# A change to a kernel

A Trainium2 kernel in Tile. Each change is traced through the code before it is run; then its result is given, and at the end why.

## The inputs

From the reference program:

~~~python
D_MODEL = 1024
BATCH = 1
SEQ = 512
DEPTH = 1
DEC_BATCH = 1
DEC_SEQ = 64
PAST_LEN = 128
CHUNK = 64
Q_BLOCK = 128
EPS = 1e-6
NEG = -1e30
D_MLSTM = D_MODEL
H_M = 4
DH_M = D_MLSTM // H_M
CONV_W = 4
H_A = 8
NOPE = 128
ROPE = 64
V_DIM = 128
Q_LORA = 384
KV_LORA = 256
D_ATT = H_A * V_DIM
ROPE_THETA = 10000.0
ATT_SCALE = (NOPE + ROPE) ** -0.5
SPLITS = (D_MLSTM, D_MLSTM, H_M, H_M, D_MLSTM, D_MLSTM, Q_LORA, KV_LORA, ROPE, D_ATT, D_MODEL, D_MODEL)
N_IN = D_MLSTM * 4 + H_M * 2 + Q_LORA + KV_LORA + ROPE + D_ATT + D_MODEL * 2
kernel_name = "mlstm_mla_gated_hybrid_stream_step"
_drawn_inputs = setup_inputs
def setup_inputs(seed: int = 0) -> dict:
    key = jax.random.key(seed)
    ks = jax.random.split(key, 32)
    f32 = jnp.float32
    def nrm(k, shape, scale):
        return jax.random.normal(k, shape, f32) * scale
    def gain(k, shape):
        return 1.0 + 0.02 * jax.random.normal(k, shape, f32)
    b_i = nrm(ks[0], (DEPTH, H_M), 0.1)
    b_f = jnp.linspace(3.0, 6.0, H_M, dtype=f32)[None, :] + nrm(ks[1], (DEPTH, H_M), 0.1)
    return {
        "x_prompt": nrm(ks[2], (BATCH, SEQ, D_MODEL), 1.0),
        "x_sample": nrm(ks[3], (DEC_BATCH, DEC_SEQ, D_MODEL), 1.0),
        "cache_ckv": nrm(ks[4], (DEPTH, DEC_BATCH, PAST_LEN, KV_LORA), 1.0),
        "cache_kr": nrm(ks[5], (DEPTH, DEC_BATCH, PAST_LEN, ROPE), 1.0),
        "state_conv": nrm(ks[6], (DEPTH, DEC_BATCH, CONV_W - 1, D_MLSTM), 1.0),
        "state_C": nrm(ks[7], (DEPTH, DEC_BATCH, H_M, DH_M, DH_M), 0.5),
        "state_n": nrm(ks[8], (DEPTH, DEC_BATCH, H_M, DH_M), 0.5),
        "state_m": nrm(ks[9], (DEPTH, DEC_BATCH, H_M), 1.0),
        "norm_g": gain(ks[10], (DEPTH, D_MODEL)),
        "w_in": nrm(ks[11], (DEPTH, D_MODEL, N_IN), D_MODEL ** -0.5),
        "b_if": jnp.concatenate([b_i, b_f], axis=-1),
        "conv_w": nrm(ks[12], (DEPTH, CONV_W, D_MLSTM), CONV_W ** -0.5),
        "conv_b": nrm(ks[13], (DEPTH, D_MLSTM), 0.02),
        "wq_m": nrm(ks[14], (DEPTH, H_M, DH_M, DH_M), DH_M ** -0.5),
        "wk_m": nrm(ks[15], (DEPTH, H_M, DH_M, DH_M), DH_M ** -0.5),
        "hnorm_g": gain(ks[16], (DEPTH, H_M, DH_M)),
        "qn_g": gain(ks[17], (DEPTH, Q_LORA)),
        "w_uq": nrm(ks[18], (DEPTH, Q_LORA, H_A * (NOPE + ROPE)), Q_LORA ** -0.5),
        "kvn_g": gain(ks[19], (DEPTH, KV_LORA)),
        "w_ukv": nrm(ks[20], (DEPTH, KV_LORA, H_A * (NOPE + V_DIM)), KV_LORA ** -0.5),
        "g_qn": gain(ks[21], (DEPTH, NOPE)),
        "g_qr": gain(ks[22], (DEPTH, ROPE)),
        "g_kn": gain(ks[23], (DEPTH, NOPE)),
        "g_kr": gain(ks[24], (DEPTH, ROPE)),
        "w_pm": nrm(ks[25], (DEPTH, D_MLSTM, D_MODEL), D_MLSTM ** -0.5),
        "w_pa": nrm(ks[26], (DEPTH, D_ATT, D_MODEL), D_ATT ** -0.5),
        "w_out": nrm(ks[27], (DEPTH, D_MODEL, D_MODEL), D_MODEL ** -0.5),
    }
def setup_inputs(seed=0):
    import zlib
    import numpy as np
    out = dict(_drawn_inputs(seed))
    spreads = {}
    factors = {'cache_kr': 3.616,
     'hnorm_g': 8.0,
     'qn_g': 8.0,
     'kvn_g': 2.88,
     'g_qn': 8.0,
     'g_qr': 8.0,
     'g_kn': 8.0}
    for name, (base, spread) in spreads.items():
        noise = np.random.default_rng([zlib.crc32(name.encode()), seed]).standard_normal(out[name].shape)
        drawn = base * np.exp(spread * noise) if base else spread * noise
        out[name] = __import__('jax').numpy.asarray(drawn.astype(out[name].dtype))
    for name, factor in factors.items():
        out[name] = (out[name] * factor).astype(out[name].dtype)
    return out
~~~

## The kernel

This version passes the check below. Parts that the changes do not touch are left out, as marked.

~~~python
from contextlib import ExitStack
import concourse.bass as bass
from concourse import mybir
from concourse._compat import with_exitstack
F32 = mybir.dt.float32
F32R = mybir.dt.float32r
BF16 = mybir.dt.bfloat16
AF = mybir.ActivationFunctionType
ALU = mybir.AluOpType
AX = mybir.AxisListType
P = 128
D = 1024
SEQ, DEC, PAST = 512, 64, 128
T = SEQ + DEC
TK = SEQ + PAST + DEC
H_M, DH = 4, 256
H_A, NOPE, ROPE, VD = 8, 128, 64, 128
QL, KL = 384, 256
QH = NOPE + ROPE
KB = D // P
EPS = 1e-6
NEG = -1e30
SCALE = float(QH) ** -0.5
HT = T // 2
START = "X0 A Q X1 C0 X2 B C1 S X3 X4 T0 L T1 T3 C3 C2 C4 T2 R T4 G0 W J"
PLAN = "K0 Z0 H0 K1 H1 Z1 M1 H2 H3 K2 Z2 M2 H4 H5 K3 Z3 M3 H6 H7"
N_SA = 3
RING = 5
O_X, O_V, O_I, O_O, O_Z = 0, 1024, 2048, 2056, 3080
O_CQ, O_KV, O_ZA, O_GM, O_GA = 4104, 4488, 4808, 5832, 6856
TILES = [(0, 128), (128, 128), (256, 128), (384, 128), (512, 64)]
KTILES = [(0, 128), (128, 128), (256, 128), (384, 128), (512, 128), (640, 64)]
@with_exitstack
def layer(ctx: ExitStack, tc, A, O):
    nc = tc.nc
    act, dve, pool, pe, sp = nc.scalar, nc.vector, nc.gpsimd, nc.tensor, nc.sync
    PSUM = bass.MemoryType.PSUM
    def mkpool(es, name, bufs=1, **kw):
        return es.enter_context(tc.tile_pool(name=name, bufs=bufs, reuse_waits="tile", **kw))
    pst = mkpool(ctx, "pst", space=PSUM)
    psa = mkpool(ctx, "psa", N_SA, space=PSUM)
    psk = mkpool(ctx, "psk", 5 - N_SA, space=PSUM)
    drm = mkpool(ctx, "drm", space=bass.MemoryType.DRAM)
    const = mkpool(ctx, "const")
    hpool = mkpool(ctx, "hT")
    gp = mkpool(ctx, "gates")
    rawp = mkpool(ctx, "raw")
    tt = mkpool(ctx, "tt")
    wr = rawp
    def SA():
        return psa.tile([P, 512], F32, tag="sa", name="sa")
    def SK():
        return psk.tile([P, 512], F32, tag="sk", name="sk")
    HALVES = (slice(0, HT), slice(HT, T))
    ident = const.tile([P, P], F32, name="ident")
    sp.dma_start(ident, A["ident"])
    mhalf = const.tile([P, 8], F32, name="mhalf")
    dve.memset(mhalf, -0.5)
    def rsqrt_of(dst, ms, n):
        pool.tensor_tensor(dst, ms, mhalf[0:n, 0:dst.shape[-1]], op=ALU.pow)
    negrow = const.tile([1, 64], BF16, name="negrow")
    dve.memset(negrow, NEG)
    indrow = const.tile([1, P], BF16, name="indrow")
    dve.memset(indrow, 0.0)
    dve.memset(indrow[:, 0:64], 1.0)
    cols = const.tile([P, 82], F32, name="cols")
    gqn_c = const.tile([P, 1], F32, name="gqn_c")
    gkn_c = cols[:, 81:82]
    def load_cols(wp):
        rows = wp.tile([82, P], F32, name="rows")
# ... lines 71 to 81 left out
    hhi = hpool.tile([P, KB, T], F32R, name="hhi")
    hlo = hpool.tile([P, KB, T], F32R, name="hlo")
    def split_of(hi, lo, src, eng=None):
        act.copy(hi, src)
        (eng or dve).tensor_tensor(lo, src, hi.bitcast(F32), op=ALU.subtract)
    def wload(src, nk, n, wp, hi_tag, lo_tag, width, bufs):
        raw = rawp.tile([P, 2 * D], F32, tag="raw", name="raw", bufs=2)[:, 0:nk * n].rearrange("p (k c) -> p k c", k=nk)
        sp.dma_start(raw, src.rearrange("(k p) c -> p k c", p=P))
        out = []
        kk = width // n
        for k0 in range(0, nk, kk):
            ks = min(kk, nk - k0)
            w = [wp.tile([P, width], F32R, tag=t, name=t, bufs=bufs)[:, 0:ks * n].rearrange("p (k c) -> p k c", k=ks)
                 for t in (hi_tag, lo_tag)]
            split_of(*w, raw[:, k0:k0 + ks])
            out.append(w)
        return out
    def gemm_f(ps, w, x, nk, c0=0):
        whi, wlo = w
        xhi, xlo = x
        trip = [(a, b, k) for a, b in ((whi, xhi), (whi, xlo), (wlo, xhi)) for k in range(nk)]
        for j, sl in enumerate(HALVES):
            for n, (a, b, k) in enumerate(trip):
                pe.matmul(ps[j], a[:, k, c0:c0 + P], b[:, k, sl], start=(n == 0), stop=(n == len(trip) - 1))
    def both(hs, ks):
        for i, x in enumerate((hhi, hlo)):
            pool.tensor_copy(hs[:, ks, i * DEC:(i + 1) * DEC], x[:, ks, SEQ:T].bitcast(F32))
    def gemm_s(out, ws, x, t0):
        trip = [(a[:, k], k0 + k) for k0, w in ws for a in w for k in range(a.shape[1])]
        for i, (a, k) in enumerate(trip):
            pe.matmul(out, x[:, k, t0:t0 + P], a, start=(i == 0), stop=(i == len(trip) - 1))
    def gemm_t(out, w, x, nk, t0, L, c0, n):
        whi, wlo = w
        xhi, xlo = x
        trip = [(a, b, k) for a, b in ((whi, xhi), (whi, xlo), (wlo, xhi)) for k in range(nk)]
        for i, (a, b, k) in enumerate(trip):
            pe.matmul(out, b[:, k, t0:t0 + L], a[:, k, c0:c0 + n],
                      start=(i == 0), stop=(i == len(trip) - 1))
    def fold(dst, ps):
        dve.tensor_copy(dst, ps[DEC:P])
        dve.tensor_tensor(dst, dst, ps[0:DEC], op=ALU.add)
    hx = (hhi, hlo)
    ring = ["b0", "b1", "b2"]
    KH = KB // 2
    def bank(tag):
        return pst.tile([P, 512], F32, tag=tag, name=tag)[:, 0:HT]
    def MM():
        out = []
        for _ in range(2):
            ring.append(ring.pop(0))
            out.append(bank(ring[-1]))
        return out
    def combos(f11, f12, f21, f22, dst, eng):
        eng.tensor_tensor(f11, f12, f11, op=ALU.subtract)
        split_of(*dst[0], f11)
        eng.tensor_tensor(f12, f22, f12, op=ALU.subtract)
        eng.tensor_tensor(f22, f22, f11, op=ALU.subtract)
        split_of(*dst[1], f22)
        split_of(*dst[2], f12)
        eng.tensor_tensor(f21, f21, f22, op=ALU.subtract)
        split_of(*dst[3], f21)
    def spair(wd, col, X, ct):
        raw = rawp.tile([P, 2 * D], F32, tag="raw", name="raw", bufs=2).rearrange("p (k c) -> p k c", k=KB)
        sp.dma_start(raw, wd[:, col:col + 2 * P].rearrange("(k p) c -> p k c", p=P))
        f11, f12, f21, f22 = (raw[:, k:k + KH, c:c + P] for c in (0, P) for k in (0, KH))
        def sw(f):
            w = [wr.tile([P, KH, P], F32R, tag=t, name=t, bufs=RING) for t in ("wh", "wl")]
            split_of(*w, f)
            return w
        tx, tz, ty = ring
        ring[:] = [ty, tz, tx]
        def prod(ps, a, b, first):
            trip = [(p, q, k) for p, q in ((0, 0), (0, 1), (1, 0)) for k in range(KH)]
            for n, (p, q, k) in enumerate(trip):
                pe.matmul(ps, a[p][:, k], X[b][q][:, k], start=(first and n == 0), stop=(n == len(trip) - 1), skip_group_check=True)
        a11 = sw(f11)
        pool.tensor_tensor(f11, f11, f21, op=ALU.subtract)
        pool.tensor_tensor(f21, f21, f22, op=ALU.add)
        px, pz = bank(tx), bank(tz)
        prod(px, a11, "B11", True)
        act.copy(ct[:, 0, 0:HT], px)
        s1 = sw(f21)
        pool.tensor_tensor(f21, f22, f11, op=ALU.subtract)
        prod(pz, s1, "T1", True)
        act.copy(ct[:, 1, HT:T], pz)
        s2 = sw(f21)
        prod(px, s2, "T2", False)
        act.copy(ct[:, 0, HT:T], px)
        a12 = sw(f12)
        pool.tensor_tensor(f12, f12, f21, op=ALU.subtract)
        py = bank(ty)
        prod(py, a12, "B21", True)
        dve.tensor_tensor(ct[:, 0, 0:HT], ct[:, 0, 0:HT], py, op=ALU.add)
        s3 = sw(f11)
        prod(px, s3, "T3", False)
        dve.tensor_tensor(ct[:, 1, HT:T], ct[:, 1, HT:T], px, op=ALU.add)
        s4 = sw(f12)
        prod(pz, s4, "B22", False)
        dve.tensor_tensor(ct[:, 0, HT:T], ct[:, 0, HT:T], pz, op=ALU.add)
        a22 = sw(f22)
        prod(px, a22, "T4", False)
        return px
    def tanh_pair(dst, ct, col):
        px = spair(A["w_in"], col, hq, ct)
        act.activation(dst[:, 0], ct[:, 0], AF.Tanh, scale=0.5)
        act.activation(dst[:, 1, HT:T], ct[:, 1, HT:T], AF.Tanh, scale=0.5)
        act.activation(dst[:, 1, 0:HT], px, AF.Tanh, scale=0.5)
        return px
    def gate_out(ct, col, scr, p):
        tanh_pair(ct, ct, col + 2 * p * P)
        sp.dma_start(scr[2 * p:2 * p + 2].rearrange("f p t -> p f t"), ct)
    hq = {n: (hhi[:, k:k + KH, s], hlo[:, k:k + KH, s]) for n, k, s in
          (("B11", 0, HALVES[0]), ("T3", 0, HALVES[1]), ("B21", KH, HALVES[0]), ("B22", KH, HALVES[1]))}
    for n in ("T1", "T2", "T4"):
        hq[n] = [tt.tile([P, KH, HT], F32R, name=n + i) for i in ("h", "l")]
    def operand(lp, tag, scr, q):
        for i in range(2):
            g = [lp.tile([P, 2, T], F32, tag=tag, name="g", bufs=2) for _ in range(2)]
            for u in range(2):
                f = 2 * i + 4 * u
                sp.dma_start(g[u], scr[f:f + 2].rearrange("f p t -> p f t"))
            s = slice(2 * i, 2 * i + 2)
            fs = [g[u][:, :, sl] for u in range(2) for sl in HALVES]
            for n, w in (("B11", 0), ("B21", 2), ("B22", 3)):
                split_of(q[n][0][:, s], q[n][1][:, s], fs[w])
            combos(*fs, [[x[:, s] for x in q[n]] for n in ("T1", "T2", "T3", "T4")], pool)
    def gated(lp, tag, ct, scr, wd, q, p):
        tg = lp.tile([P, 2, T], F32, tag=tag, name="tg", bufs=2)
        sp.dma_start(tg, scr[2 * p:2 * p + 2].rearrange("f p t -> p f t"))
        px = spair(wd, 2 * p * P, q, ct)
        dve.scalar_tensor_tensor(tg[:, 0], tg[:, 0], 1.0, ct[:, 0], ALU.add, ALU.mult)
        dve.scalar_tensor_tensor(tg[:, 1, HT:T], tg[:, 1, HT:T], 1.0, ct[:, 1, HT:T], ALU.add, ALU.mult)
        dve.scalar_tensor_tensor(tg[:, 1, 0:HT], tg[:, 1, 0:HT], 1.0, px, ALU.add, ALU.mult)
        return tg
    acol = gp.tile([P, 5, 4], F32, name="acol")
    wst = gp.tile([P, 5, 4], F32, name="wst")
    emc = gp.tile([P, 5, 4], F32, name="emc")
    decB = gp.tile([P, 5, 4], F32, name="decB")
    gT = gp.tile([P, 2, 5, 4], F32, name="gT")
    dve.memset(gT[64:P, 0, 4], NEG)
    dve.memset(gT[64:P, 1, 4], 100.0)
    gscr = drm.tile([2, 20, P], F32, name="gscr")
    gmscr = drm.tile([KB, P, T], F32, name="gmscr")
    gascr = drm.tile([KB, P, T], F32, name="pascr")
    hascr = drm.tile([KB, P, T], F32, name="hascr")
    hmscr = drm.tile([KB, P, T], F32, name="hmscr")
    mla_es = ctx.enter_context(ExitStack())
    mp = mkpool(mla_es, "mla", side="right")
    cqhi = mp.tile([P, 3, T + DEC], F32R, name="cqhi")
    cqlo = mp.tile([P, 3, SEQ], F32R, name="cqlo")
    ckhi = mp.tile([P, 2, TK + DEC], F32R, name="ckhi")
    cklo = mp.tile([P, 2, TK - DEC], F32R, name="cklo")
    krhi = mp.tile([P, TK], F32R, name="krhi")
    krlo = mp.tile([P, TK], F32R, name="krlo")
    cgq = mp.tile([P, 5, ROPE], F32, name="cgq")
    sgq = mp.tile([P, 5, ROPE], F32, name="sgq")
    with ExitStack() as es:
        s0 = mkpool(es, "start0", side="right")
        s1 = mkpool(es, "start", side="right")
        sw = mkpool(es, "startw", side="right")
        s2 = mkpool(es, "start2", side="right")
        nB = s0.tile([P, D], F32, tag="nB", name="nB", bufs=1)
        ones = s0.tile([P, P], F32, name="ones")
        dve.memset(ones, 1.0)
        small = {}
        for name, n in (("qn_g", QL), ("kvn_g", KL), ("g_kr", ROPE), ("g_qr", ROPE), ("b_if", 8)):
            small[name] = s0.tile([P, n], F32, name=name + "_b")
        wrm = s2.tile([P, P], BF16, name="wrm")
# ... lines 250 to 253 left out
        cos2 = s2.tile([P, 5, ROPE], F32, name="cos2")
        sin2 = s2.tile([P, 5, ROPE], F32, name="sin2")
        cgk = s2.tile([P, 5, ROPE], F32, name="cgk")
        sgk = s2.tile([P, 5, ROPE], F32, name="sgk")
        gq = s2.tile([P, ROPE], F32, name="gq")
        def load_small():
            for name in list(small)[1:]:
                sp.dma_start(small[name], A[name].rearrange("o d -> (o d)").partition_broadcast(P))
            for tb, src in ((cos2, A["cos2"]), (sin2, A["sin2"])):
                sp.dma_start(tb, src)
            pool.tensor_scalar(gq, small["g_qr"], SCALE, None, ALU.mult)
            for cg, sg, g in ((cgk, sgk, small["g_kr"]), (cgq, sgq, gq)):
                pool.tensor_tensor(cg, cos2, g.unsqueeze(1).broadcast_to([P, 5, ROPE]), op=ALU.mult)
                for a, b in ((0, 32), (32, 0)):
                    pool.tensor_tensor(sg[:, :, a:a + 32], sin2[:, :, a:a + 32],
                                       g[:, b:b + 32].unsqueeze(1).broadcast_to([P, 5, 32]), op=ALU.mult)
        NKV = KL + ROPE
        wB = [sw.tile([P, KB, NKV + 8], F32R, name=f"wB{i}") for i in range(2)]
        wA = [sw.tile([P, KB, QL], F32R, name=f"wA{i}") for i in range(2)]
        hs = s2.tile([P, KB, P], F32R, name="hs")
        rif = s2.tile([P, KB, 8], F32, name="rif")
        def load_a():
            for k0 in range(0, KB, 4):
                raw = rawp.tile([P, 2 * D], F32, tag="raw", name="raw", bufs=2)[:, 0:4 * QL].rearrange("p (k c) -> p k c", k=4)
                for k in (0, 2):
                    sp.dma_start(raw[:, k:k + 2], A["w_in"][(k0 + k) * P:(k0 + k + 2) * P, O_CQ:O_CQ + QL].rearrange("(k p) c -> p k c", p=P))
                    split_of(wA[0][:, k0 + k:k0 + k + 2], wA[1][:, k0 + k:k0 + k + 2], raw[:, k:k + 2])
        def load_b():
            sp.dma_start(rif, A["w_in"][:, O_I:O_I + 8].rearrange("(k p) c -> p k c", p=P))
            split_of(wB[0][:, :, NKV:], wB[1][:, :, NKV:], rif)
            for k0 in range(0, KB, 4):
                raw = rawp.tile([P, 2 * D], F32, tag="raw", name="raw", bufs=2)[:, 0:4 * NKV].rearrange("p (k c) -> p k c", k=4)
                for k in (0, 2):
                    sp.dma_start(raw[:, k:k + 2], A["w_in"][(k0 + k) * P:(k0 + k + 2) * P, O_KV:O_KV + NKV].rearrange("(k p) c -> p k c", p=P))
                    split_of(wB[0][:, k0 + k:k0 + k + 2, 0:NKV], wB[1][:, k0 + k:k0 + k + 2, 0:NKV], raw[:, k:k + 2])
        def xtile():
            return s1.tile([P, 2 * T], F32, tag="xt", name="xt", bufs=3)
        def h_combos():
            for k in range(KH):
                ks = slice(k, k + 1)
                ft = xtile().rearrange("p (f t) -> p f t", f=4)
                fs = [ft[:, i:i + 1] for i in range(4)]
                for f, n in zip(fs, ("B11", "T3", "B21", "B22")):
                    pool.tensor_tensor(f, hq[n][0][:, ks].bitcast(F32), hq[n][1][:, ks].bitcast(F32), op=ALU.add)
                combos(*fs, [[x[:, ks] for x in hq[n]] for n in ("T1", "T2", "T3", "T4")], pool)
        def gm_plain(i):
            ct = xtile().rearrange("p (f t) -> p f t", f=2)
            for f in range(2):
                w = wload(A["w_in"][:, O_GM + (2 * i + f) * P:O_GM + (2 * i + f + 1) * P], KB, P, wr, "wh", "wl", 512, RING)
                ps = MM()
                for j, sl in enumerate(HALVES):
                    trip = [(u, a, x, k) for u in range(2) for a, x in ((0, hhi), (0, hlo), (1, hhi)) for k in range(KH)]
                    for n, (u, a, x, k) in enumerate(trip):
                        pe.matmul(ps[j], w[u][a][:, k], x[:, u * KH + k, sl], start=(n == 0), stop=(n == len(trip) - 1))
                for j, sl in enumerate(HALVES):
                    act.activation(ct[:, f, sl], ps[j], AF.Tanh, scale=0.5)
            sp.dma_start(gmscr[2 * i:2 * i + 2].rearrange("f p t -> p f t"), ct)
        def rope_t(dst, xr, cg, sg, n, L, eng):
            t = s2.tile([P, ROPE], F32, tag="rt", name="rt", bufs=2)
            eng.tensor_tensor(t[0:L, 0:32], xr[0:L, 32:64], sg[0:L, n, 0:32], op=ALU.mult)
            eng.tensor_tensor(t[0:L, 32:64], xr[0:L, 0:32], sg[0:L, n, 32:64], op=ALU.mult)
            eng.tensor_tensor(dst, xr[0:L], cg[0:L, n], op=ALU.mult)
            eng.tensor_tensor(dst, dst, t[0:L], op=ALU.add)
        def x_tile(n):
            t0, L = TILES[n]
            xt = xtile()[:, 0:D]
            sp.dma_start(xt[0:L], A["x_prompt"][t0:t0 + L] if n < 4 else A["x_sample"])
            if n == 0:
                sp.dma_start(nB, A["norm_g"].rearrange("o d -> (o d)").partition_broadcast(P))
            st = s1.tile([P, 8], F32, tag="st", name="st", bufs=3)
            xs = s1.tile([P, D], F32, tag="xs", name="xs", bufs=1)
            act.activation(xs[0:L], xt[0:L], AF.Square, scale=D ** -0.5, accum_out=st[0:L, 0:1])
            dve.tensor_scalar(st[0:L, 1:2], st[0:L, 0:1], EPS, None, ALU.add)
            rsqrt_of(st[0:L, 2:3], st[0:L, 1:2], L)
            dve.scalar_tensor_tensor(xs[0:L], xt[0:L], st[0:L, 2:3], nB[0:L], ALU.mult, ALU.mult)
            for q in range(2):
                ps = SA()
                for k in range(4):
                    kk = 4 * q + k
                    pe.transpose(ps[:, k * P:k * P + L], xs[0:L, kk * P:(kk + 1) * P], ident[0:L, 0:L])
                pv = ps.rearrange("p (k t) -> p k t", k=4)[:, :, 0:L]
                qk = slice(4 * q, 4 * q + 4)
                split_of(hhi[:, qk, t0:t0 + L], hlo[:, qk, t0:t0 + L], pv)
                if n == 4:
                    both(hs, qk)
        def cq_tile(n):
# ... lines 340 to 342 left out
            cqn = s2.tile([P, QL], F32, tag="cqn", name="cqn", bufs=2)
# ... lines 344 to 349 left out
            sq = s2.tile([P, QL], F32, tag="sq", name="sq", bufs=1)
            s4 = s2.tile([P, 2], F32, tag="s4", name="s4", bufs=2)
# ... lines 352 to 360 left out
        def ck_tile(n):
# ... lines 362 to 365 left out
            else:
                gemm_s(ps[:, 0:NKV + 8], [(0, wB)], hs, 0)
                pn = s2.tile([P, QL], F32, tag="cqn", name="cqn", bufs=2)
# ... lines 369 to 371 left out
            sq = s2.tile([P, QL], F32, tag="sq", name="sq", bufs=1)
            s4 = s2.tile([P, 4], F32, tag="s5", name="s5", bufs=2)
# ... lines 374 to 377 left out
            ckn = s2.tile([P, KL], F32, tag="ckn", name="ckn", bufs=2)
            dve.scalar_tensor_tensor(ckn[0:L], ck, s4[0:L, 2:3], small["kvn_g"][0:L], ALU.mult, ALU.mult)
            krn = s2.tile([P, ROPE], F32, tag="krn", name="krn", bufs=2)
# ... lines 381 to 383 left out
            kro = s2.tile([P, 2, ROPE], F32, tag="kro", name="kro", bufs=2)
# ... lines 385 to 393 left out
        def latent(ckn, kro, kt0, L):
            ps = SA()
            for k in range(2):
                pe.transpose(ps[:, k * P:k * P + L], ckn[0:L, k * P:(k + 1) * P], ident[0:L, 0:L])
            pe.transpose(ps[:, 2 * P:2 * P + L], kro[0:L].rearrange("p a b -> p (a b)"), ident[0:L, 0:L])
            pv = ps.rearrange("p (k t) -> p k t", k=4)[:, 0:2, 0:L]
            split_of(ckhi[:, :, kt0:kt0 + L], cklo[:, :, kt0:kt0 + L] if L == P else ckhi[:, :, TK:], pv)
            split_of(krhi[:, kt0:kt0 + L], krlo[:, kt0:kt0 + L], ps[:, 2 * P:2 * P + L])
        def gates():
            gw = s0.tile([P, D], F32, tag="nB", name="gwork", bufs=1)
            g = gw[:, 7 * P:7 * P + 120].rearrange("p (a b) -> p a b", a=6)
            def gt(i):
                return g[:, i].rearrange("p (t h) -> p t h", t=5)
# ... lines 407 to 432 left out
            rw = gp.tile([1, 6, 20], F32, name="mrows")
# ... lines 434 to 467 left out
        def past():
            pk = s2.tile([P, KL], F32, tag="ckn", name="ckn", bufs=2)
            sp.dma_start(pk, A["cache_ckv"])
            pr = s2.tile([P, 2, ROPE], F32, tag="kro", name="kro", bufs=2)
            for a in range(2):
                sp.dma_start(pr[:, a], A["cache_kr"])
            latent(pk, pr, SEQ, PAST)
        def load_q():
            sp.dma_start(small["qn_g"], A["qn_g"].rearrange("o d -> (o d)").partition_broadcast(P))
        steps = {"Q": load_q, "X": x_tile, "A": load_a, "S": load_small, "B": load_b, "L": lambda: load_cols(s2), "C": cq_tile,
                 "T": ck_tile, "R": past, "J": gates, "W": h_combos, "G": gm_plain}
        for tok in START.split():
            steps[tok[0]](*(int(a) for a in tok[1:]))
    with ExitStack() as es:
        zp = mkpool(es, "zp", side="right")
        cw = mkpool(es, "cw", side="right")
        ap = mkpool(es, "att", side="right")
        ak = mkpool(es, "atk", side="right")
        aq = mkpool(es, "atq", side="right")
        def q_tile(wq, n, qT, qrT):
            t0, L = TILES[n]
            ps = SK()
            qs = ap.tile([P, 2, QH], F32, tag="qs", name="qs", bufs=2)
            pv = ps[:, 0:2 * QH].rearrange("p (h c) -> p h c", h=2)
            if n < 4:
                gemm_t(ps[:, 0:2 * QH], wq, (cqhi, cqlo), 3, t0, L, 0, 2 * QH)
                dve.tensor_copy(qs, pv)
            else:
                gemm_s(ps[:, 0:2 * QH], [(0, wq)], cqhi, t0)
                fold(qs[0:L], pv)
            r4 = ap.tile([P, 4], F32, tag="r4", name="r4", bufs=3)
            sq = ap.tile([P, NOPE], F32, tag="sq", name="sq", bufs=1)
            for hh in range(2):
                act.activation(sq[0:L], qs[0:L, hh, 0:NOPE], AF.Square, scale=NOPE ** -0.5, accum_out=r4[0:L, hh:hh + 1])
                act.activation(sq[0:L, 0:ROPE], qs[0:L, hh, NOPE:], AF.Square, scale=ROPE ** -0.5, accum_out=r4[0:L, 2 + hh:3 + hh])
            dve.tensor_scalar(r4[0:L], r4[0:L], EPS, None, ALU.add)
            rsqrt_of(r4[0:L], r4[0:L], L)
            qr = ap.tile([P, 2, ROPE], F32, tag="qr", name="qr", bufs=1)
            for hh in range(2):
                dve.tensor_scalar(qs[0:L, hh, NOPE:], qs[0:L, hh, NOPE:], r4[0:L, 2 + hh:3 + hh], None, ALU.mult)
                dve.tensor_scalar(qs[0:L, hh, 0:NOPE], qs[0:L, hh, 0:NOPE], r4[0:L, hh:hh + 1], None, ALU.mult)
            xr = qs[:, :, NOPE:]
            t = ap.tile([P, 2, ROPE], F32, tag="rt", name="rt", bufs=1)
            for a, b in ((0, 32), (32, 0)):
                pool.tensor_tensor(t[0:L, :, a:a + 32], xr[0:L, :, b:b + 32],
                                   sgq[0:L, n, a:a + 32].unsqueeze(1).broadcast_to([L, 2, 32]), op=ALU.mult)
            pool.tensor_tensor(qr[0:L], xr[0:L], cgq[0:L, n].unsqueeze(1).broadcast_to([L, 2, ROPE]), op=ALU.mult)
            pool.tensor_tensor(qr[0:L], qr[0:L], t[0:L], op=ALU.add)
            q2 = ap.tile([P, 2, 2, ROPE], F32R, tag="q2", name="q2", bufs=1)
            dve.tensor_copy(q2[0:L, :, 0], qr[0:L])
            dve.tensor_tensor(q2[0:L, :, 1], qr[0:L], q2[0:L, :, 0].bitcast(F32), op=ALU.subtract)
            yield
            ps2 = SK()
            for hh in range(2):
                pe.transpose(ps2[:, hh * P:hh * P + L], qs[0:L, hh, 0:NOPE], ident[0:L, 0:L])
                pe.transpose(ps2[:, (2 + hh) * P:(2 + hh) * P + L], q2[0:L, hh].rearrange("p s c -> p (s c)").bitcast(F32), ident[0:L, 0:L])
            for hh in range(2):
                act.activation(qT[hh][:, t0:t0 + L], ps2[:, hh * P:hh * P + L], AF.Copy, scale=gqn_c)
            dve.tensor_copy(qrT[:, :, t0:t0 + L], ps2.rearrange("p (k t) -> p k t", k=4)[:, 2:4, 0:L])
            yield
        def k_tile(wk, n, kT, v):
# ... lines 529 to 531 left out
            kn = ap.tile([P, 2, NOPE], F32, tag="kn", name="kn", bufs=2)
# ... lines 533 to 540 left out
            r2 = ap.tile([P, 2], F32, tag="r2", name="r2", bufs=3)
            sq = ap.tile([P, NOPE], F32, tag="sq", name="sq", bufs=1)
# ... lines 543 to 555 left out
        def soft(ps, L, n):
            pt = aq.tile([P, n], F32, tag=f"P{n}", name=f"P{n}", bufs=1)
            sc = ap.tile([P, 4], F32, tag="sc", name="sc", bufs=4)
            dve.tensor_reduce(sc[0:L, 0:1], ps, AX.X, ALU.max, negate=True)
            act.activation(pt[0:L, 0:n], ps, AF.Exp, bias=sc[0:L, 0:1], accum_out=sc[0:L, 1:2])
            dve.reciprocal(sc[0:L, 2:3], sc[0:L, 1:2])
            dve.tensor_scalar(pt[0:L, 0:n], pt[0:L, 0:n], sc[0:L, 2:3], 0.5, ALU.mult, ALU.mult)
            return pt
        def PT():
            return zp.tile([P, 2, T], F32, tag="ct", name="ct", bufs=2)
        def z_pair(p):
            ct = PT()
            px = spair(A["w_in"], O_ZA + 2 * p * P, hq, ct)
            for e, parts in ((0, ((ct[:, 0], slice(0, T)),)), (1, ((ct[:, 1, HT:T], HALVES[1]), (px, HALVES[0])))):
                th = zp.tile([P, T], F32, tag="th", name="th", bufs=1)
                for z, sl in parts:
                    act.activation(th[:, sl], z, AF.Tanh, scale=0.5)
                    dve.scalar_tensor_tensor(ct[:, e, sl], th[:, sl], 1.0, z, ALU.add, ALU.mult)
            return ct
        def head(h, hh, qT, qrT, kT, v, za):
# ... lines 576 to 590 left out
            pT = aq.tile([P, 10 * P], F32, tag="pT", name="pT", bufs=1)
# ... lines 592 to 604 left out
            pTs = aq.tile([P, nk], F32, tag=f"P{nk}", name="pTs", bufs=1)[:, 0:2 * DEC].rearrange("p (a t) -> p a t", a=2)
# ... lines 606 to 616 left out
        def kq(p):
            qT = [aq.tile([P, T], F32, tag="qT", name="qT", bufs=4) for _ in range(2)]
            qrT = aq.tile([P, 2, T], F32R, tag="qrT", name="qrT", bufs=2)
            kT = [ak.tile([P, TK], F32, tag="kT", name="kT", bufs=4) for _ in range(2)]
            v = ak.tile([P, 6, 2, VD], F32, tag="v", name="v", bufs=2)
# ... lines 622 to 646 left out
    NP = 3 + T + 3
    DV = DH + 2
    with ExitStack() as es:
        lp = mkpool(es, "mlstm", side="right")
        mask = lp.tile([P, P], F32, name="mask")
        pool.memset(mask, 0.0)
        pool.affine_select(mask, mask, pattern=[[1, P]], compare_op=ALU.is_ge, fill=NEG, base=0, channel_multiplier=-1)
        stash = lp.tile([P, 2, 3, KB], F32, name="stash")
        nstash = lp.tile([P, 2, H_M, 2], F32, name="nstash")
# ... lines 656 to 658 left out
        def PT():
            return lp.tile([P, 2, T], F32, tag="ct", name="ct", bufs=2)
        def conv_pair(h, uhi, ulo):
            ct = PT()
            px = spair(A["w_in"], O_X + 2 * h * P, hq, ct)
            for e in range(2):
                conv_block(2 * h + e, uhi, ulo, e, (px if e else ct[:, 0, 0:HT], ct[:, e, HT:T]))
        def conv_block(b, uhi, ulo, e, ps):
            xp = lp.tile([P, NP], F32, tag="xp", name="xp", bufs=1)
            dve.memset(xp[:, 0:3], 0.0)
            dve.tensor_copy(xp[:, SEQ + 3:SEQ + 6], cols[:, 0:24].rearrange("p (j b) -> p j b", b=8)[:, :, b])
            act.copy(xp[:, 3:3 + HT], ps[0])
            act.copy(xp[:, 3 + HT:3 + SEQ], ps[1][:, 0:SEQ - HT])
            act.copy(xp[:, 6 + SEQ:6 + T], ps[1][:, SEQ - HT:HT])
            dve.tensor_copy(stash[:, 0, :, b], xp[:, SEQ:SEQ + 3])
            dve.tensor_copy(stash[:, 1, :, b], xp[:, NP - 3:NP])
            W = NP - 3
            acc = lp.tile([P, W], F32, tag="acc", name="acc", bufs=2)
            dve.tensor_scalar(acc, xp[:, 0:W], cols[:, 32 + b:33 + b], cols[:, 64 + b:65 + b], ALU.mult, ALU.add)
            for j in range(1, 4):
                dve.scalar_tensor_tensor(acc, xp[:, j:j + W], cols[:, 32 + 8 * j + b:33 + 8 * j + b], acc, ALU.mult, ALU.add)
            th = lp.tile([P, W], F32, tag="th", name="th", bufs=1)
            act.activation(th, acc, AF.Tanh, scale=0.5)
            dve.scalar_tensor_tensor(acc, th, 1.0, acc, ALU.add, ALU.mult)
            for d0, s0, n in ((0, 0, SEQ), (SEQ, SEQ + 3, DEC)):
                split_of(uhi[:, e, d0:d0 + n], ulo[:, e, d0:d0 + n], acc[:, s0:s0 + n])
        def v_pair(h, va):
            ct = PT()
            px = spair(A["w_in"], O_V + 2 * h * P, hq, ct)
            act.copy(ct[:, 1, 0:HT], px)
# ... lines 689 to 698 left out
        def gate_pair(h, gate):
            tanh_pair(gate, PT(), O_O + 2 * h * P)
            tz = lp.tile([P, 2, T], F32, tag="tz", name="tz", bufs=2)
            ct = PT()
            px = tanh_pair(tz, ct, O_Z + 2 * h * P)
            dve.scalar_tensor_tensor(tz[:, 0], tz[:, 0], 1.0, ct[:, 0], ALU.add, ALU.mult)
            dve.scalar_tensor_tensor(tz[:, 1, HT:T], tz[:, 1, HT:T], 1.0, ct[:, 1, HT:T], ALU.add, ALU.mult)
            dve.scalar_tensor_tensor(tz[:, 1, 0:HT], tz[:, 1, 0:HT], 1.0, px, ALU.add, ALU.mult)
            dve.scalar_tensor_tensor(gate, gate, 1.0, tz, ALU.add, ALU.mult)
        def mhead(h):
            uhi = lp.tile([P, 2, T], F32R, tag="uhi", name="uhi", bufs=1)
            ulo = lp.tile([P, 2, T], F32R, tag="ulo", name="ulo", bufs=1)
            conv_pair(h, uhi, ulo)
            gate = lp.tile([P, 2, T], F32, tag="gate", name="gate", bufs=2)
            gate_pair(h, gate)
            hgB = lp.tile([P, DH], F32, tag="hgB", name="hgB", bufs=2)
            sp.dma_start(hgB, A["hnorm_g"][h].partition_broadcast(P))
            pool.tensor_scalar(hgB, hgB, 0.25, None, ALU.mult)
            va = [lp.tile([P, 5, DV], F32R, tag=f"va{i}", name=f"va{i}", bufs=1) for i in range(2)]
# ... lines 718 to 722 left out
            qf = lp.tile([P, 2, T], F32, tag="qf", name="qf", bufs=1)
            kf = lp.tile([P, 2, T], F32, tag="kf", name="kf", bufs=1)
# ... lines 725 to 731 left out
            E = lp.tile([P, 5, P], F32, tag="E", name="E", bufs=1)
            wi = lp.tile([P, 5, P], F32, tag="wi", name="wi", bufs=1)
# ... lines 734 to 738 left out
            tm = lp.tile([P, 2, T], F32, tag="tm", name="tm", bufs=2)
            Chl = [lp.tile([P, 2, DV], F32R, tag=f"C{i}", name=f"C{i}", bufs=1) for i in range(2)]
            C = {}
            def three(out, a, b, first, last):
                for i, (x, y) in enumerate(((a[0], b[0]), (a[0], b[1]), (a[1], b[0]))):
                    pe.matmul(out, x, y, start=(first and i == 0), stop=(last and i == 2))
            for c in (4, 0, 1, 2, 3):
# ... lines 746 to 748 left out
                if c in (0, 4):
                    C[s] = lp.tile([P, 2, DV], F32, tag="Cf", name="Cf", bufs=2)
# ... lines 751 to 760 left out
                SE = lp.tile([P, P], F32, tag="SE", name="SE", bufs=2)
                dve.tensor_tensor(SE[0:L, 0:L], ps[0:L, 0:L], E[0:L, c, 0:L], op=ALU.mult)
                SEs = [lp.tile([P, P], F32R, tag=f"SE{i}", name=f"SE{i}", bufs=2) for i in range(2)]
                split_of(SEs[0][0:L, 0:L], SEs[1][0:L, 0:L], SE[0:L, 0:L])
                if inter:
                    qi = lp.tile([P, 2, P], F32, tag="qi", name="qi", bufs=1)
                    pool.tensor_tensor(qi[:, :, 0:L], qf[:, :, t0:t0 + L],
                                       wi[:, c, 0:L].unsqueeze(1).broadcast_to([P, 2, L]), op=ALU.mult)
                    qis = [lp.tile([P, 2, P], F32R, tag=f"qi{i}", name=f"qi{i}", bufs=1) for i in range(2)]
# ... lines 770 to 773 left out
                kw = [lp.tile([P, DH], F32R, tag=f"kw{i}", name=f"kw{i}", bufs=2 - i) for i in range(2)]
# ... lines 775 to 789 left out
                sc = lp.tile([P, 8], F32, tag="sc", name="sc", bufs=3)
                hn = lp.tile([P, DH], F32, tag="hn", name="hn", bufs=2)
# ... lines 792 to 815 left out
        orow = lp.tile([48, P], F32, name="orow")
        nrow = lp.tile([16, P], F32, name="nrow")
# ... lines 818 to 822 left out
    with ExitStack() as es:
        lp = mkpool(es, "fin", side="right")
        hs = lp.tile([P, KB, P], F32R, name="hs")
        aq = {n: [lp.tile([P, KH, HT], F32R, name="a" + n + i) for i in ("h", "l")]
              for n in ("B11", "B21", "B22", "T1", "T2", "T3", "T4")}
        operand(lp, "g", hascr, aq)
        for p in range(KB // 2):
            ct = lp.tile([P, 2, T], F32, tag="ct", name="ct", bufs=2)
            ta = gated(lp, "gm", ct, gascr, A["w_pa"], aq, p)
            sp.dma_start(gascr[2 * p:2 * p + 2].rearrange("f p t -> p f t"), ta)
        operand(lp, "g", hmscr, hq)
        mhi, mlo = ([q[i] for q in (aq["B11"], aq["B21"], aq["B22"], aq["T1"])] for i in range(2))
        mt = [[x.rearrange("p k t -> p (k t)").rearrange("p (k t) -> p k t", k=2) for x in m] for m in (mhi, mlo)]
        for p in range(KB // 2):
            ta = lp.tile([P, 2, T], F32, tag="ga", name="ta", bufs=2)
            sp.dma_start(ta, gascr[2 * p:2 * p + 2].rearrange("f p t -> p f t"))
            ct = lp.tile([P, 2, T], F32, tag="ct", name="ct", bufs=2)
            tg = gated(lp, "gm", ct, gmscr, A["w_pm"], hq, p)
            dve.tensor_tensor(tg, tg, ta, op=ALU.add)
            split_of(mt[0][p], mt[1][p], tg)
            for i in range(2):
                pool.tensor_copy(hs[:, 2 * p:2 * p + 2, i * DEC:(i + 1) * DEC], mt[i][p][:, :, SEQ:T].bitcast(F32))
        NB = 256
        for nb in range(D // NB):
            cs = slice(nb * NB, (nb + 1) * NB)
            w = wload(A["w_out"][:, cs], KB, NB, wr, "wh", "wl", 512, RING)
            for n, (t0, L) in enumerate(TILES):
                xt = lp.tile([P, NB], F32, tag="xr", name="xr", bufs=3)
# ... lines 851 to 854 left out
                y = lp.tile([P, NB], F32, tag="y", name="y", bufs=3)
# ... lines 856 to 864 left out
_IN = {
# ... lines 866 to 872 left out
_OUT = [
# ... lines 874 to 881 left out
def kernel(**inputs):
# ... lines 883 to 888 left out
    def add(name, a):
        arrays["in_" + name] = a
        A[name] = nc.dram_tensor("in_" + name, a.shape, F32, kind="ExternalInput").ap()
# ... lines 892 to 902 left out
    for name, shape, _ in _OUT:
        O[name] = nc.dram_tensor("out_" + name, shape, F32, kind="ExternalOutput").ap()
# ... lines 905 to 909 left out
~~~

## The check

Each version is built for the chip and then run in the instruction-level simulator with its race detector on. The run must end, and the outputs must be finite and agree with the reference within bounds. A version can fail by a data race, a semaphore race, a deadlock, NaN or inf, wrong values, a read of memory that it has not written, or a refusal by the build. The simulator fills memory that was never written with NaN and refuses most reads of bytes that still belong to an earlier tile. Tile gives a tile its slot at its first write; tiles of one tag take their slots in the order in which the code first writes them, while other ready work may be reordered; a deadlock over slots is found when the kernel is built.

## Change 1, to the kernel above

~~~diff
--- before.py
+++ after.py
@@ -46,6 +46,7 @@
     gp = mkpool(ctx, "gates")
     rawp = mkpool(ctx, "raw")
     tt = mkpool(ctx, "tt")
+    ctp = mkpool(ctx, "ct")
     wr = rawp
     def SA():
         return psa.tile([P, 512], F32, tag="sa", name="sa")
@@ -123,6 +124,8 @@
     hx = (hhi, hlo)
     ring = ["b0", "b1", "b2"]
     KH = KB // 2
+    def PT():
+        return ctp.tile([P, 2, T], F32, tag="ct", name="ct", bufs=2)
     def bank(tag):
         return pst.tile([P, 512], F32, tag=tag, name=tag)[:, 0:HT]
     def MM():
@@ -227,19 +230,19 @@
     hmscr = drm.tile([KB, P, T], F32, name="hmscr")
     mla_es = ctx.enter_context(ExitStack())
     mp = mkpool(mla_es, "mla", side="right")
+    krhi = mp.tile([P, TK], F32R, name="krhi")
+    krlo = mp.tile([P, TK], F32R, name="krlo")
     cqhi = mp.tile([P, 3, T + DEC], F32R, name="cqhi")
     cqlo = mp.tile([P, 3, SEQ], F32R, name="cqlo")
     ckhi = mp.tile([P, 2, TK + DEC], F32R, name="ckhi")
     cklo = mp.tile([P, 2, TK - DEC], F32R, name="cklo")
-    krhi = mp.tile([P, TK], F32R, name="krhi")
-    krlo = mp.tile([P, TK], F32R, name="krlo")
     cgq = mp.tile([P, 5, ROPE], F32, name="cgq")
     sgq = mp.tile([P, 5, ROPE], F32, name="sgq")
     with ExitStack() as es:
+        sw = mkpool(es, "startw", side="right")
+        s1 = mkpool(es, "start", side="right")
+        s2 = mkpool(es, "start2", side="right")
         s0 = mkpool(es, "start0", side="right")
-        s1 = mkpool(es, "start", side="right")
-        sw = mkpool(es, "startw", side="right")
-        s2 = mkpool(es, "start2", side="right")
         nB = s0.tile([P, D], F32, tag="nB", name="nB", bufs=1)
         ones = s0.tile([P, P], F32, name="ones")
         dve.memset(ones, 1.0)
@@ -479,10 +482,10 @@
         for tok in START.split():
             steps[tok[0]](*(int(a) for a in tok[1:]))
     with ExitStack() as es:
-        zp = mkpool(es, "zp", side="right")
         cw = mkpool(es, "cw", side="right")
         ap = mkpool(es, "att", side="right")
         ak = mkpool(es, "atk", side="right")
+        zp = mkpool(es, "zp", side="right")
         aq = mkpool(es, "atq", side="right")
         def q_tile(wq, n, qT, qrT):
             t0, L = TILES[n]
@@ -561,8 +564,6 @@
             dve.reciprocal(sc[0:L, 2:3], sc[0:L, 1:2])
             dve.tensor_scalar(pt[0:L, 0:n], pt[0:L, 0:n], sc[0:L, 2:3], 0.5, ALU.mult, ALU.mult)
             return pt
-        def PT():
-            return zp.tile([P, 2, T], F32, tag="ct", name="ct", bufs=2)
         def z_pair(p):
             ct = PT()
             px = spair(A["w_in"], O_ZA + 2 * p * P, hq, ct)
@@ -647,6 +648,9 @@
     NP = 3 + T + 3
     DV = DH + 2
     with ExitStack() as es:
+        lu = mkpool(es, "conv", side="right")
+        lg = mkpool(es, "gate", side="right")
+        lz = mkpool(es, "gatez", side="right")
         lp = mkpool(es, "mlstm", side="right")
         mask = lp.tile([P, P], F32, name="mask")
         pool.memset(mask, 0.0)
@@ -656,15 +660,13 @@
         Cp = O["C_p"].rearrange("(h e p) v -> h p e v", h=H_M, p=P)
         Cs = O["C_s"].rearrange("(h e p) v -> h p e v", h=H_M, p=P)
         Ci = A["state_C"].rearrange("(h e p) v -> h p e v", h=H_M, p=P)
-        def PT():
-            return lp.tile([P, 2, T], F32, tag="ct", name="ct", bufs=2)
         def conv_pair(h, uhi, ulo):
             ct = PT()
             px = spair(A["w_in"], O_X + 2 * h * P, hq, ct)
             for e in range(2):
                 conv_block(2 * h + e, uhi, ulo, e, (px if e else ct[:, 0, 0:HT], ct[:, e, HT:T]))
         def conv_block(b, uhi, ulo, e, ps):
-            xp = lp.tile([P, NP], F32, tag="xp", name="xp", bufs=1)
+            xp = lu.tile([P, NP], F32, tag="xp", name="xp", bufs=1)
             dve.memset(xp[:, 0:3], 0.0)
             dve.tensor_copy(xp[:, SEQ + 3:SEQ + 6], cols[:, 0:24].rearrange("p (j b) -> p j b", b=8)[:, :, b])
             act.copy(xp[:, 3:3 + HT], ps[0])
@@ -673,11 +675,11 @@
             dve.tensor_copy(stash[:, 0, :, b], xp[:, SEQ:SEQ + 3])
             dve.tensor_copy(stash[:, 1, :, b], xp[:, NP - 3:NP])
             W = NP - 3
-            acc = lp.tile([P, W], F32, tag="acc", name="acc", bufs=2)
+            acc = lu.tile([P, W], F32, tag="acc", name="acc", bufs=2)
             dve.tensor_scalar(acc, xp[:, 0:W], cols[:, 32 + b:33 + b], cols[:, 64 + b:65 + b], ALU.mult, ALU.add)
             for j in range(1, 4):
                 dve.scalar_tensor_tensor(acc, xp[:, j:j + W], cols[:, 32 + 8 * j + b:33 + 8 * j + b], acc, ALU.mult, ALU.add)
-            th = lp.tile([P, W], F32, tag="th", name="th", bufs=1)
+            th = lu.tile([P, W], F32, tag="th", name="th", bufs=1)
             act.activation(th, acc, AF.Tanh, scale=0.5)
             dve.scalar_tensor_tensor(acc, th, 1.0, acc, ALU.add, ALU.mult)
             for d0, s0, n in ((0, 0, SEQ), (SEQ, SEQ + 3, DEC)):
@@ -698,7 +700,7 @@
                 split_of(va[0][0:DEC, 4, es_], va[1][0:DEC, 4, es_], ps[0:DEC, 0:P])
         def gate_pair(h, gate):
             tanh_pair(gate, PT(), O_O + 2 * h * P)
-            tz = lp.tile([P, 2, T], F32, tag="tz", name="tz", bufs=2)
+            tz = lz.tile([P, 2, T], F32, tag="tz", name="tz", bufs=2)
             ct = PT()
             px = tanh_pair(tz, ct, O_Z + 2 * h * P)
             dve.scalar_tensor_tensor(tz[:, 0], tz[:, 0], 1.0, ct[:, 0], ALU.add, ALU.mult)
@@ -706,10 +708,10 @@
             dve.scalar_tensor_tensor(tz[:, 1, 0:HT], tz[:, 1, 0:HT], 1.0, px, ALU.add, ALU.mult)
             dve.scalar_tensor_tensor(gate, gate, 1.0, tz, ALU.add, ALU.mult)
         def mhead(h):
-            uhi = lp.tile([P, 2, T], F32R, tag="uhi", name="uhi", bufs=1)
-            ulo = lp.tile([P, 2, T], F32R, tag="ulo", name="ulo", bufs=1)
+            uhi = lu.tile([P, 2, T], F32R, tag="uhi", name="uhi", bufs=1)
+            ulo = lu.tile([P, 2, T], F32R, tag="ulo", name="ulo", bufs=1)
             conv_pair(h, uhi, ulo)
-            gate = lp.tile([P, 2, T], F32, tag="gate", name="gate", bufs=2)
+            gate = lg.tile([P, 2, T], F32, tag="gate", name="gate", bufs=2)
             gate_pair(h, gate)
             hgB = lp.tile([P, DH], F32, tag="hgB", name="hgB", bufs=2)
             sp.dma_start(hgB, A["hnorm_g"][h].partition_broadcast(P))
@@ -821,22 +823,25 @@
             sp.dma_start(O[cn].rearrange("j (b p) -> (j b) p", p=P), orow[24 * s:24 * s + 24])
             sp.dma_start(O[nn].rearrange("h (e p) -> (h e) p", p=P), nrow[8 * s:8 * s + 8])
     with ExitStack() as es:
+        f1 = mkpool(es, "fin1", side="right")
         lp = mkpool(es, "fin", side="right")
+        f2 = mkpool(es, "fin2", side="right")
         hs = lp.tile([P, KB, P], F32R, name="hs")
-        aq = {n: [lp.tile([P, KH, HT], F32R, name="a" + n + i) for i in ("h", "l")]
+        fp = {"B11": f1, "T1": f2, "T2": f2}
+        aq = {n: [fp.get(n, lp).tile([P, KH, HT], F32R, name="a" + n + i) for i in ("h", "l")]
               for n in ("B11", "B21", "B22", "T1", "T2", "T3", "T4")}
-        operand(lp, "g", hascr, aq)
+        operand(f1, "g", hascr, aq)
         for p in range(KB // 2):
-            ct = lp.tile([P, 2, T], F32, tag="ct", name="ct", bufs=2)
+            ct = PT()
             ta = gated(lp, "gm", ct, gascr, A["w_pa"], aq, p)
             sp.dma_start(gascr[2 * p:2 * p + 2].rearrange("f p t -> p f t"), ta)
-        operand(lp, "g", hmscr, hq)
+        operand(f1, "g", hmscr, hq)
         mhi, mlo = ([q[i] for q in (aq["B11"], aq["B21"], aq["B22"], aq["T1"])] for i in range(2))
         mt = [[x.rearrange("p k t -> p (k t)").rearrange("p (k t) -> p k t", k=2) for x in m] for m in (mhi, mlo)]
         for p in range(KB // 2):
             ta = lp.tile([P, 2, T], F32, tag="ga", name="ta", bufs=2)
             sp.dma_start(ta, gascr[2 * p:2 * p + 2].rearrange("f p t -> p f t"))
-            ct = lp.tile([P, 2, T], F32, tag="ct", name="ct", bufs=2)
+            ct = PT()
             tg = gated(lp, "gm", ct, gmscr, A["w_pm"], hq, p)
             dve.tensor_tensor(tg, tg, ta, op=ALU.add)
             split_of(mt[0][p], mt[1][p], tg)
~~~

### Trace

**Step 1. The diff in order.**
- A new pool `ctp = mkpool(ctx, "ct")` is opened on the outer context, default side, after `tt`. It lives to the end of `layer`.
- A new shared `PT()` draws `[P, 2, T]` F32, tag `ct`, bufs 2, from `ctp`.
- `krhi`/`krlo` move to the front of `mp`; shapes are unchanged.
- The start pools are opened in another order: `sw, s1, s2, s0`.
- `zp` opens after `ak`; the attention `PT` from `zp` is removed, so `zp` keeps only `th`.
- mLSTM: new right pools `lu` (xp, acc, th, uhi, ulo), `lg` (gate) and `lz` (tz); the local `PT` is removed.
- Final phase: `f1` (aB11, tag `g`), `lp`, `f2` (aT1, aT2); `ct` now comes from `PT()`.
- No PSUM tag, DMA, matmul flag or index is edited.

**Step 2. Do all names resolve?**
`PT` is defined in the body of `layer` before every caller, and `T` is a module constant (576). `z_pair`, `conv_pair`, `v_pair` and `gate_pair` now take it from the enclosing scope. `lu`, `lg` and `lz` are opened before `mhead` is defined. `fp.get(n, lp)` picks `f1`, `f2` or `lp`, each open at that line. `fp` is a new name that no other printed line uses. `operand(f1, "g", ...)` calls `lp.tile` on its own parameter, which is `f1`. Names are in order.

**Step 3. Does the shared `ct` tag deadlock over two slots?**
`gate_pair` takes one `PT()` for `tanh_pair(gate, PT(), ...)`; its last reads are the activations into `gate`, traced before the second `PT()`. The second is released after `dve.scalar_tensor_tensor(tz[:, 0], ..., ct[:, 0], ...)`. `conv_pair` holds one through two `conv_block` calls. Each of these holds one slot at a time. In attention, PLAN gives `Z1 M1 H2 H3 K2 Z2 M2`. A pair's `ct` from Z1 is kept for its heads, M1 takes the other slot and ends with its DMA to the scratch, and Z2 then takes that other slot. M2 needs the slot of Z1, whose heads H2 and H3 are traced earlier. The uses form no cycle, and the count of two is what `zp` gave. In the last phase `gated` reads `ct` fully before the next pass, so p=0 and p=1 take slots 0 and 1, and p=2 waits for p=0's reads, which are already traced.

**Step 4. Are tiles fully written before they are read?**
Trip `spair`: `ct[:,0,0:HT]`, `ct[:,1,HT:T]` and `ct[:,0,HT:T]` are written by `act.copy`; `ct[:,1,0:HT]` is not, and callers use `px` there. `gate_out` uses `tanh_pair(ct, ct, ...)`, which fills `dst[:, 1, 0:HT]` from `px` before the DMA. `v_pair` copies it with `act.copy(ct[:, 1, 0:HT], px)`. The pool move changes none of these writes.

**Step 5. Do the views over the moved operands hold?**
`mt` views `aq["B11"], aq["B21"], aq["B22"], aq["T1"]`, each as one tile: 4*288 = 1152 elements becomes 2*576. Each view stays inside a single tile, so splitting the tiles across pools moves no view past an end. `f1`, `lp` and `f2` all stay open through the loop. Engine legality is unchanged: each moved tile is SBUF with the same dtype.

**Step 6. Does everything fit in SBUF during the start phase?**
The new pool lives alongside start, which had no `ct` before. In bytes per partition:

Outer, printed tiles:
- const: 512+32+128+256+328+4 = 1260.
- hT: 2 * 8*576*4 = 36864.
- gates: 4*80 + 160 + 480 = 960.
- raw: 2*8192 + 10*2048 (wh, wl, RING 5) = 36864.
- tt: 6 * 4*288*4 = 27648.
- Sum 103596.

`mp`: 7680 + 6144 + 6144 + 5120 + 2816 + 2816 + 1280 + 1280 = 33280.

Start:
- s0: nB 4096, ones 512, small (384+256+64+64+8)*4 = 3104; 7712.
- s1: xt 3*4608 = 13824, st 96, xs 4096; 18016.
- sw: wB 2*8*328*4 = 20992, wA 2*8*384*4 = 24576; 45568.
- s2: wrm 256, four tables 5120, gq 256, hs 4096, rif 256, rows 512, rt 512, cqn 3072, sq 1536, s4 and s5 48, ckn 2048, krn 512, kro 1024; 19248.
- Sum 90544.

Total before the change: 103596 + 33280 + 90544 = 227420. The Trainium skill's SBUF page gives 224 KiB = 229376 bytes active per partition, and about 208 KiB = 212992 after the descriptor scratch.

**Step 7. Resolving the conflict with 208 KiB.**
The passing code already exceeds 212992, so the 208 KiB figure cannot be what bounds this build. The final phase confirms it: 103596 + hs 4096 + aq 64512 + g, gm, ct, ga 4*9216 + xr and y 6144 = 215212, also above 212992. The applicable ceiling is at most the physical 229376, which leaves the old start phase at most 1956 bytes.

**Step 8. The addition.**
`ctp` needs 2 slots of 2*576*4 = 4608, so 9216 bytes. New start peak: 227420 + 9216 = 236636, which is 7260 above 229376. Does the diff free anything in start? Reordering `sw, s1, s2, s0` and moving `krhi` change addresses only; no tile shrinks or leaves. Padding and unseen tiles only raise the total.

**Step 9. Could `ctp` cost nothing until attention?**
`PT()` is first called after the start stack closes, and a slot is given at first write. But `ctp` is entered on `ctx` before `mla_es` and start. Earlier outer pools also receive tiles after later pools open: `rw` in `gp` is requested inside `gates`, long after `rawp` and `tt`. A pool's extent therefore appears to be settled from all its tags over its lifetime. That the start phase was packed to within 2 KiB of the physical size fits this. The exact moment of reservation is not in the printed code, and remains the one doubt.

**Step 10. The other phases.**
Attention, mLSTM and final each swap an inner `ct` of 9216 for the outer one and split pools without new tiles, so their totals stay put.

**Step 11. Weighing.**
Names, lifetimes, slot turns and views all close. The only finding is space: the outer `ct` pool overlaps a start phase with less than 2 KiB free and asks for 9 KiB. It would be met at the build, before any simulation. The forecast is a refusal for lack of SBUF.

Verdict before the run: the build refuses it (chance of passing: 21 in 100).

### Result

The version was refused by the build.

~~~text
ValueError: Not enough space for pool "start2" with 18.875 kb per partition, max_allocated=0 in MemoryType.SB. There was 17.96875 kb per partition left
  Pool allocated at kernel.py:39
  line 911, in kernel: layer(tc, A, O)
~~~

## Trying a fix

Step 8 found it: the outer `ctp` takes 9216 bytes beside the start pools. `start2` asks 18.875 kb (19328 bytes) of 17.96875 kb (18400), with `start0`'s 7712 still to come. A repair must supply 8640 bytes; `xt` has `ct`'s slot size, so it can share those slots.

~~~diff
--- before.py
+++ after.py
@@ -291,5 +291,5 @@
                     split_of(wB[0][:, k0 + k:k0 + k + 2, 0:NKV], wB[1][:, k0 + k:k0 + k + 2, 0:NKV], raw[:, k:k + 2])
         def xtile():
-            return s1.tile([P, 2 * T], F32, tag="xt", name="xt", bufs=3)
+            return PT().rearrange("p f t -> p (f t)")
         def h_combos():
             for k in range(KH):
~~~

Dropping `xt` frees 13824 bytes of `start`: 32224 are left before `start2`, 12896 after it, and `start0` needs 7712. Later phases keep their totals. Each `xtile()` caller holds one slot, released by work traced before the next request, so two slots in place of three should not deadlock. The double rearrange has a precedent in `mt`. The main risk is a later pool or schedule fault that the refusal hid. Chance of passing: 82 in 100.

The patched version passed the check.

The run confirms that the start phase fits once `xt` is gone and that two slots neither deadlock nor race; the patched version was not run on a chip. The patch cures the fault and keeps `ctp`, the split pools and their new order. It gives up the third slot of `xt`, so fewer `x_tile` inputs can be in flight. The run did not test the pool reordering or the `krhi` move alone.

## Why change 1 failed

Pools open at the same time must fit together, and a pool counts with its full slots even in a phase that first writes none of them. The refusal bears this rule out. With tiles padded to 32 bytes, the start phase stood at 227616 bytes before the change, 576 under the ceiling of 228192 that the message implies. That spare, with `ct` kept in the inner pools of later phases, was what protected these tiles.

On a chip. The build refuses this version, so no program exists and nothing reaches a chip.

The trace in hindsight. Step 8 decided it: 9216 bytes added to a nearly full start phase, nothing freed. Several sums are low because small tiles are not padded to 32 bytes. Step 6's `start2` sum of "19248" is 19328, because the `s4` and `s5` slots pad to 32 bytes each. In the same way const is 1312 and not 1260, gates is 1024 and not 960, the outer sum is 103712 and not 103596, and the total before the change is 227616 and not 227420. Step 7's 215212 becomes 215328 and step 8's 236636 becomes 236832; neither changes what its step concludes. Step 8's "7260 above" is right for its own sums against 229376; with padding and the implied ceiling of 228192 the overrun is 8640. The spare of 576 lies inside step 7's bound of 1956. Step 3 also ends the second `PT()` of `gate_pair` one line too early: the next line still reads `ct[:, 1, HT:T]`. Its finding about the slots stands. The refusal settles step 9's doubt: the outer `ct` pool counts during start although the failing version first calls `PT()` after that phase. Step 9 had inferred this from `rw` without a rule. The patched version calls `PT()` in start as well, through `xtile()`, so the slots that are counted there are also used there.

To carry over. When a pool moves from inner scopes to one that also encloses another phase, add its full slots to that phase's total, in padded bytes, even if no tile of it is used there.
